# A change to a kernel

A Trainium2 kernel in Tile. Each change is traced through the code before it is run; then its result is given, and at the end why.

## The reference

~~~python
import jax, jax.numpy as jnp
from jax import lax
import numpy as np
D_MODEL = 1024
BATCH = 1
SEQ = 2048
DEPTH = 1
N_ATTN_HEADS = 8
HEAD_DIM = 64
ATTN_WIDTH = N_ATTN_HEADS * HEAD_DIM
DILATED_PATTERNS = ((128, 1), (512, 4), (2048, 16))
SPAN = 128
MAX_DILATION = 16
PAD_MULT = MAX_DILATION * SPAN
LRU_WIDTH = D_MODEL // 2
N_LRU_BLOCKS = 8
LRU_BLOCK = LRU_WIDTH // N_LRU_BLOCKS
CONV_WIDTH = 4
LRU_C = 8.0
MIX_WIDTH = ATTN_WIDTH + LRU_WIDTH
IN_WIDTH = 3 * ATTN_WIDTH + 2 * LRU_WIDTH
D_FF = 4 * D_MODEL
NORM_EPS = 1e-6
kernel_name = "hybrid_dilated_attn_rglru_block"
def rms_norm(x, g):
    xf = x.astype(jnp.float32)
    y = xf * lax.rsqrt(jnp.mean(xf * xf, axis=-1, keepdims=True) + NORM_EPS)
    return (y * g.astype(jnp.float32)).astype(x.dtype)
def dilated_branch(q, k, v, window, dilation):
    b, sp, h, dh = q.shape
    span = window // dilation
    nb = sp // (dilation * span)
    def split(t):
        return t.reshape(b, nb, span, dilation, h, dh).transpose(0, 3, 4, 1, 2, 5)
    def with_prev(t):
        prev = jnp.pad(t, ((0, 0), (0, 0), (0, 0), (1, 0), (0, 0), (0, 0)))[:, :, :, :-1]
        return jnp.concatenate([prev, t], axis=4)
    qb = split(q)
    kb = with_prev(split(k))
    vb = with_prev(split(v))
    s = jnp.einsum('bchnqd,bchnkd->bchnqk', qb, kb,
                   preferred_element_type=jnp.float32) * (HEAD_DIM ** -0.5)
    qi = jnp.arange(span)[:, None]
    kj = jnp.arange(2 * span)[None, :]
    dist = span + qi - kj
    blk = jnp.arange(nb)[:, None, None]
    valid = (dist >= 0) & (dist <= span) & ((blk > 0) | (kj >= span))
    s = jnp.where(valid, s, -jnp.inf)
    mx = jnp.max(s, axis=-1, keepdims=True)
    p = jnp.exp(s - mx)
    den = jnp.sum(p, axis=-1)
    o = jnp.einsum('bchnqk,bchnkd->bchnqd', p, vb.astype(jnp.float32)) / den[..., None]
    lse = mx[..., 0] + jnp.log(den)
    o = o.transpose(0, 3, 4, 1, 2, 5).reshape(b, sp, h, dh)
    lse = lse.transpose(0, 3, 4, 1, 2).reshape(b, sp, h)
    return o, lse
def dilated_attention(q, k, v):
    b, s, h, dh = q.shape
    sp = -(-s // PAD_MULT) * PAD_MULT
    pad = ((0, 0), (0, sp - s), (0, 0), (0, 0))
    qp, kp, vp = jnp.pad(q, pad), jnp.pad(k, pad), jnp.pad(v, pad)
    outs, lses = [], []
    for window, dilation in DILATED_PATTERNS:
        o, l = dilated_branch(qp, kp, vp, window, dilation)
        outs.append(o)
        lses.append(l)
    wts = jax.nn.softmax(jnp.stack(lses, axis=0), axis=0)
    o = jnp.einsum('pbsh,pbshd->bshd', wts, jnp.stack(outs, axis=0))
    return o[:, :s].astype(q.dtype)
def causal_depthwise_conv(x, w, bias):
    c = x.shape[-1]
    y = lax.conv_general_dilated(x, w[:, None, :].astype(x.dtype), window_strides=(1,),
                                 padding=[(CONV_WIDTH - 1, 0)],
                                 dimension_numbers=('NWC', 'WIO', 'NWC'),
                                 feature_group_count=c)
    return y + bias.astype(x.dtype)
def rg_lru(x, w_r, b_r, w_i, b_i, lam):
    b, s, c = x.shape
    xf = x.astype(jnp.float32)
    xb = xf.reshape(b, s, N_LRU_BLOCKS, LRU_BLOCK)
    r = jax.nn.sigmoid(jnp.einsum('bsnc,ncd->bsnd', xb, w_r.astype(jnp.float32)).reshape(b, s, c)
                       + b_r.astype(jnp.float32))
    i = jax.nn.sigmoid(jnp.einsum('bsnc,ncd->bsnd', xb, w_i.astype(jnp.float32)).reshape(b, s, c)
                       + b_i.astype(jnp.float32))
    log_a = -LRU_C * r * jax.nn.softplus(-lam.astype(jnp.float32))
    a = jnp.exp(log_a)
    u = jnp.sqrt(-jnp.expm1(2.0 * log_a)) * (i * xf)
    def combine(left, right):
        a_l, h_l = left
        a_r, h_r = right
        return a_l * a_r, a_r * h_l + h_r
    _, h = lax.associative_scan(combine, (a, u), axis=1)
    return h.astype(x.dtype)
def hybrid_mixer(h, w_in, conv_w, conv_b, w_r, b_r, w_i, b_i, lam, w_out):
    b, s, _ = h.shape
    z = h @ w_in
    q, k, v, xr, gr = jnp.split(
        z, [ATTN_WIDTH, 2 * ATTN_WIDTH, 3 * ATTN_WIDTH, 3 * ATTN_WIDTH + LRU_WIDTH], axis=-1)
    shp = (b, s, N_ATTN_HEADS, HEAD_DIM)
    attn = dilated_attention(q.reshape(shp), k.reshape(shp), v.reshape(shp)).reshape(b, s, ATTN_WIDTH)
    xr = causal_depthwise_conv(xr, conv_w, conv_b)
    rec = rg_lru(xr, w_r, b_r, w_i, b_i, lam) * jax.nn.gelu(gr)
    return jnp.concatenate([attn.astype(h.dtype), rec.astype(h.dtype)], axis=-1) @ w_out
def squared_relu_mlp(h, w1, w2):
    a = jax.nn.relu(h @ w1)
    return (a * a) @ w2
def setup_inputs(seed: int = 0) -> dict:
    key = jax.random.key(seed)
    ks = jax.random.split(key, 20)
    f32 = jnp.float32
    def gain(k):
        return 1.0 + 0.05 * jax.random.normal(k, (DEPTH, D_MODEL), f32)
    u = jax.random.uniform(ks[10], (DEPTH, LRU_WIDTH), f32, 0.9, 0.999)
    a0 = u ** (1.0 / LRU_C)
    lru_lambda = jnp.log(a0) - jnp.log1p(-a0)
    return {
        "x": jax.random.normal(ks[0], (BATCH, SEQ, D_MODEL), f32),
        "mix_norm_pre": gain(ks[1]),
        "mix_norm_post": gain(ks[2]),
        "mlp_norm_pre": gain(ks[3]),
        "mlp_norm_post": gain(ks[4]),
        "w_in": jax.random.normal(ks[5], (DEPTH, D_MODEL, IN_WIDTH), f32) * D_MODEL ** -0.5,
        "conv_w": jax.random.normal(ks[6], (DEPTH, CONV_WIDTH, LRU_WIDTH), f32) * CONV_WIDTH ** -0.5,
        "conv_b": 0.01 * jax.random.normal(ks[7], (DEPTH, LRU_WIDTH), f32),
        "w_rgate": jax.random.normal(ks[8], (DEPTH, N_LRU_BLOCKS, LRU_BLOCK, LRU_BLOCK), f32) * LRU_BLOCK ** -0.5,
        "b_rgate": 0.01 * jax.random.normal(ks[9], (DEPTH, LRU_WIDTH), f32),
        "w_igate": jax.random.normal(ks[11], (DEPTH, N_LRU_BLOCKS, LRU_BLOCK, LRU_BLOCK), f32) * LRU_BLOCK ** -0.5,
        "b_igate": 0.01 * jax.random.normal(ks[12], (DEPTH, LRU_WIDTH), f32),
        "lru_lambda": lru_lambda,
        "w_out": jax.random.normal(ks[13], (DEPTH, MIX_WIDTH, D_MODEL), f32) * MIX_WIDTH ** -0.5,
        "w_ff_in": jax.random.normal(ks[14], (DEPTH, D_MODEL, D_FF), f32) * D_MODEL ** -0.5,
        "w_ff_out": jax.random.normal(ks[15], (DEPTH, D_FF, D_MODEL), f32) * D_FF ** -0.5,
    }
def reference(x, mix_norm_pre, mix_norm_post, mlp_norm_pre, mlp_norm_post, w_in, conv_w, conv_b,
              w_rgate, b_rgate, w_igate, b_igate, lru_lambda, w_out, w_ff_in, w_ff_out):
    for l in range(DEPTH):
        h = rms_norm(x, mix_norm_pre[l])
        m = hybrid_mixer(h, w_in[l], conv_w[l], conv_b[l], w_rgate[l], b_rgate[l],
                         w_igate[l], b_igate[l], lru_lambda[l], w_out[l])
        x = x + rms_norm(m, mix_norm_post[l])
        h = rms_norm(x, mlp_norm_pre[l])
        x = x + rms_norm(squared_relu_mlp(h, w_ff_in[l], w_ff_out[l]), mlp_norm_post[l])
    return x
_drawn_inputs = setup_inputs
def setup_inputs(seed=0):
    import zlib
    import numpy as np
    out = dict(_drawn_inputs(seed))
    spreads = {}
    factors = {'b_rgate': 30.511, 'b_igate': 23.993}
    for name, (base, spread) in spreads.items():
        noise = np.random.default_rng([zlib.crc32(name.encode()), seed]).standard_normal(out[name].shape)
        drawn = base * np.exp(spread * noise) if base else spread * noise
        out[name] = __import__('jax').numpy.asarray(drawn.astype(out[name].dtype))
    for name, factor in factors.items():
        out[name] = (out[name] * factor).astype(out[name].dtype)
    return out
~~~

## The kernel

This version passes the check below. Parts that the changes do not touch are left out, as marked.

~~~python
import collections
import contextlib
import numpy as np
import concourse.bass as bass
import concourse.tile as tile
from concourse import mybir
F32 = mybir.dt.float32
F32R = mybir.dt.float32r
AF = mybir.ActivationFunctionType
ALU = mybir.AluOpType
PSUM = bass.MemoryType.PSUM
DRAM = bass.MemoryType.DRAM
P = 128
S = 2048
D = 1024
KT = D // P
TB = 512
NTB = S // TB
HD = 64
NP = 4
NQ = S // P
DFF = 4096
HT = 1024
FT = DFF // P
FC = 2
NC = 4
MR = P // NC
NBH = HT // TB
NQH = HT // P
SQ2PI = 0.7978845608028654
EPS = 1e-6
NEG = -1.0e30
def f32(ap):
    return ap.bitcast(F32)
def by_residue(ap):
    return ap.rearrange("p (c m) -> p c m", c=NC)
def in_time(ap):
    return ap.rearrange("p (m c) -> p c m", c=NC)
def split(nc, hi, lo, src, lo_eng=None):
    return (nc.scalar.copy(out=hi, in_=src),
            (lo_eng or nc.vector).tensor_tensor(out=lo, in0=src, in1=f32(hi), op=ALU.subtract))
def rsqrt_mean(nc, pool, ss, k, name, eps, e=None):
# ... lines 43 to 58 left out
    else:
        v.tensor_scalar(out=t, in0=t, scalar1=1.5, scalar2=None, op0=ALU.add)
        v.tensor_tensor(out=r, in0=t, in1=r0, op=ALU.mult)
    return r
def sumsq(nc, p, acc, src, name):
    junk = p.tile([P, src.shape[-1]], mybir.dt.bfloat16, tag="junk", bufs=1, name=f"junk_{name}")
    nc.scalar.activation(out=junk, in_=src, func=AF.Square, accum_out=acc)
# ... lines 66 to 80 stand in the diff
        for half in range(2):
            k0 = half * (KT // 2)
            raw = (px or self.pa).tile([P, KT // 2, P], F32, tag="wraw", bufs=6 if px else 2, name=f"wraw{hf}_{ct}_{half}")
            nc.sync.dma_start(out=raw, in_=self.w_in[ct, :, k0:k0 + KT // 2, :])
            split(nc, hi[:, k0:k0 + KT // 2, :], lo[:, k0:k0 + KT // 2, :], raw, lo_eng=lo_eng or self.lo)
        return hi, lo
# ... lines 87 to 89 left out
        lo = p.tile([P, KT, P], F32R, tag="wL", bufs=4, name=f"wL0_{ct}")
        raws = [p.tile([P, KT // 2, P], F32, tag="wraw", bufs=6, name=f"wraw0_{ct}_{i}") for i in range(2)]
        jobs = list(START)
# ... lines 93 to 100 left out
    def load_norm(self, tb, px=None):
# ... lines 102 to 111 left out
                    t = self.pa.tile([P, TB], F32, tag="t512", bufs=3, name=f"xn{tb}_{j}_{i}")
# ... lines 113 to 116 left out
        self.norm[tb] = rsqrt_mean(nc, p, ss[:, 0, :], n, f"x{tb}", self.cst["eps"], nc.gpsimd if px else None)
    def load_x(self, tb, px=None, also=None):
        nc, p = self.nc, self.p
        cs = slice(tb * TB, (tb + 1) * TB)
# ... lines 121 to 143 left out
    def spread_norm(self, tb):
        nc, p, r = self.nc, self.p, self.norm[tb]
        pbc = self.bank("X", f"pbc{tb}")
        for j in range(TB // P):
            dg = self.pa.tile([P, P], F32, tag="dg", bufs=2, name=f"dg{tb}_{j}")
            nc.vector.tensor_scalar(out=dg, in0=self.cst["ident"], scalar1=r[:, j:j + 1], scalar2=None, op0=ALU.mult)
            nc.tensor.matmul(pbc[:, j * P:(j + 1) * P], self.cst["ones"], dg, start=True, stop=True)
        bcast = p.tile([P, TB], F32, tag="bc", bufs=2, name=f"bc{tb}")
        nc.scalar.copy(out=bcast, in_=pbc)
        self.bc[tb % NBH] = bcast
    def product(self, hf, ct, w, b, tag="P"):
        hi, lo = w
        pe = self.nc.tensor
        z = self.bank(tag, f"z{hf}_{ct}_{b}")
        for k in range(KT):
            hh, hl = self.h[b][k]
# ... lines 160 to 206 stand in the diff
        self.cw = p.tile([P, 4, 4], F32, tag="cw", name="cw")
        nc.gpsimd.dma_start(out=self.cw, in_=conv_w)
        vec = self.vec = {}
        for nm, a in (("cb", conv_b), ("br", b_r), ("bi", b_i), ("lam", lam)):
            vec[nm] = p.tile([P, 4], F32, tag=f"vec_{nm}", name=f"vec_{nm}")
            nc.gpsimd.dma_start(out=vec[nm], in_=a)
        self.bd = {}
# ... lines 214 to 218 left out
        nl, ab, e, q, q2, hs = [p.tile([P, 4], F32, tag=f"sp{i}", name=f"sp{i}") for i in range(6)]
# ... lines 220 to 231 left out
        v.scalar_tensor_tensor(out=hs, in0=hs, scalar=2.0, in1=nl, op0=ALU.mult, op1=ALU.add)
        self.ncs = p.tile([P, 4], F32, tag="ncs", name="ncs")
        self.pcs = p.tile([P, 4], F32, tag="pcs", name="pcs")
        v.tensor_scalar(out=self.ncs, in0=hs, scalar1=-4.0, scalar2=None, op0=ALU.mult)
# ... lines 236 to 297 stand in the diff
    nc = tc.nc
    v, s, g, pe = nc.vector, nc.scalar, nc.gpsimd, nc.tensor
    ident = cst["ident"]
    NK = (hf + 1) * HT
    NX = 2 * (hf + 1)
    mask_a = p.tile([P, 2 * P], F32, tag="mask_a", name=f"mask_a{hf}")
    nc.sync.dma_start(out=mask_a, in_=mask_a_d)
    mask_b = p.tile([P, NX * P], F32, tag="mask_b", name=f"mask_b{hf}")
# ... lines 306 to 320 left out
        tags, bufs, n = (("thA", "tlA"), 1, n) if part == "A" else (("thB", "tlB"), 2, n)
# ... lines 322 to 324 left out
        s.copy(out=t, in_=o[HD:P, :])
        v.tensor_tensor(out=dst, in0=o[0:HD, :].rearrange(pat, **kw), in1=t.rearrange(pat, **kw), op=ALU.add)
    def softmax_rows(st, u, cols, sp, sm, parts, mask, name):
# ... lines 328 to 335 left out
            mx = st[:, 0, u, cols[0]:cols[0] + len(parts)]
        v.tensor_scalar(out=neg, in0=mx, scalar1=-1.0, scalar2=None, op0=ALU.mult)
        def exps(parts=list(parts)):
# ... lines 339 to 347 stand in the diff
        qs = pw.tile([P, HT], F32R, tag="w", bufs=WB, name=f"qs{n_}") if hf else p.tile([P, HT], F32R, tag="qs", bufs=2, name=f"qs{n_}")
        if px:
            kh, kl = [px.tile([P, NK], F32R, tag="r", bufs=4, name=f"k{x}{n_}") for x in "hl"]
# ... lines 351 to 353 left out
        qa = (pw or p).tile([P, HT], F32R, tag="w" if hf else "qa", bufs=WB if hf else 1, name=f"qa{n_}")
        yield qs, kh, kl, vb, qa
        nc.sync.dma_start(out=f32(qs), in_=f32(scr["q"][hf][pr][u].rearrange("a c t -> c a t")))
# ... lines 357 to 364 stand in the diff
                nc.sync.dma_start(out=f32(t[:, x * HT:(x + 1) * HT]), in_=f32(twice(scr["k"][x][pr][u, a])))
                yield
        for x in range(hf + 1):
            if x:
# ... lines 369 to 376 stand in the diff
        na = pj.tile([P, HT], F32, tag="na", bufs=1 + hf, name=f"na{n_}")
        nb = pj.tile([P, HT], F32, tag="nb", bufs=1 + hf, name=f"nb{n_}")
        return st, na, nb
    def values_a(pr):
        n_ = f"{hf}_{pr}"
        va = p.tile([P, NQH + hf, 2 * P], F32R, tag="va", bufs=1, name=f"va{n_}")
        if hf:
            nc.sync.dma_start(out=f32(va[:, 0, :]), in_=f32(scr["v"][0][pr][TB:HT, :].rearrange("(c n m) d -> c m n d", c=NC, m=MR)[:, :, 3]))
        for c in range(NC):
            cs = slice(c * MR, (c + 1) * MR)
            for i in range(NBH):
                t0 = i * TB + c * P
                (g if hf else nc.sync).dma_start(out=f32(va[cs, hf + 4 * i:hf + 4 * i + 4, :]),
                                                 in_=f32(scr["v"][hf][pr][t0:t0 + P, :].rearrange("(n m) d -> m n d", m=MR)))
        return va
    def units(pr):
        env = {}
# ... lines 394 to 401 stand in the diff
                if u not in env:
                    env["l", u] = head_loads(pr, u)
                    env[u] = next(env["l", u])
                for _ in env["l", u]:
                    if not rest:
# ... lines 407 to 449 left out
            def values():
                th, tl = loc["p"]
                o = bank("o", f"oA{n_}_{b}")
                keys = [(4 * b + j, (2 * j + 1) * P, min(2 * j + 3, 8) * P) for j in (0, 2, 1, 3)]
                keys.insert(2, (4 * b - 1, 0, P))
                keys = [k for k in keys if k[0] + hf >= 0]
                for i, (kb, c0, c1) in enumerate(keys):
                    j = c0 // (2 * P)
                    dst = o[:, j * P:j * P + c1 - c0]
                    for x in (th, tl):
                        pe.matmul(dst, env["va"][:, kb + hf, ud], x[:, c0:c1], start=(i == 0 and x is th),
                                  stop=(i == len(keys) - 1 and x is tl))
                fold(runs(env["na"])[row, b], o, "p (n c m) -> p n c m", c=NC, m=MR)
# ... lines 463 to 519 left out
        todo = []
        for u in range(2):
            todo += [part_a(u, b) for b in range(NBH)] + [part_b(u, c) for c in range(NC)]
        def ending():
            return join(pr, env["st"], env["na"], env["nb"])
        return todo, ending, [head(u) for u in range(2)]
    def join(pr, st, na, nb):
# ... lines 527 to 560 left out
        def weights(b):
            cc = (pw or p).tile([P, 2, TB], F32, tag="w" if hf else "co", bufs=WB if hf else 1, name=f"co{hf}_{pr}_{b}")
            for i in range(2):
                for u in range(2):
# ... lines 565 to 572 stand in the diff
                yield
                weights(b)
                if hf and not amid:
                    weights(1)
                for _ in range(5 if amid else 0):
                    yield
            cc = ccs[b]
            e.tensor_tensor(out=na[:, cs], in0=na[:, cs], in1=cc[:, 0], op=ALU.mult)
            if amid:
                yield
            e.tensor_tensor(out=nb[:, cs], in0=nb[:, cs], in1=cc[:, 1], op=ALU.mult)
            if amid:
# ... lines 585 to 604 stand in the diff
GB = 6
SB = 4
BANKS = {"P": 2, "X": 1, "B": 2, "T": 2, "O": 1}
RINGS = {"A": "PPX", "C": "TTO"}
class Shared:
    def __init__(self, pg, bank):
        self.pg, self.bank = pg, bank
    def r(self, name, shape=(P, 4, TB)):
        return self.px.tile(list(shape), F32, tag="r", bufs=RB, name=name)
    def w(self, name, shape=(P, D)):
        return self.px.tile(list(shape), F32, tag="w", bufs=WB, name=name)
    def pair(self, name, shape):
        return [self.pg.tile(list(shape), F32R, tag=f"f{x}", bufs=GB, name=f"{name}{x}") for x in "HL"]
    def s(self, name, shape, dt=F32):
        return self.pg.tile(list(shape), dt, tag="s", bufs=SB, name=name)
def split_there(nc, hi, lo, lo_eng=None):
# ... lines 621 to 623 left out
    wo = {}
    for k in reversed(order):
        wo[k] = [p.tile([P, D], F32R, tag=f"wo{x}{k}", name=f"wo{x}{hf}_{k}") for x in "HL"]
    for k in order:
        hi, lo = wo[k]
# ... lines 629 to 636 left out
    def __init__(self, nc, p, name, bufs=4):
        self.nc, self.st = nc, p.tile([P, 7], F32, tag="nm", bufs=bufs, name=f"nm_{name}")
        self.first, self.second = self.st[:, 0:1], self.st[:, 1:2]
# ... lines 640 to 654 left out
    for g0 in range(0, KT, 4):
        n = f"{hf}_{t}_{g0}"
        hi, lo = sh.pair(f"m{n}", (P, 4, P))
        k0 = order[g0]
# ... lines 659 to 665 left out
        self.nc, self.sh, self.p, self.scr, self.hf, self.wo, self.order, self.x = tc.nc, sh, p, scr, hf, wo, order, x
        self.ahead = self.load(0)
        self.gb = []
        for n, src in (("2", g2), ("3", g3)):
# ... lines 670 to 672 left out
    def product(self, t, i, mx):
        pe, order = self.nc.tensor, self.order
        o = self.sh.bank("AC"[i], f"m{self.hf}_{t}_{i}")
        ds = slice(i * TB, (i + 1) * TB)
        for k in order:
            (mh, ml), (wh, wl) = mx[k], self.wo[k]
            pe.matmul(o, mh, wh[:, ds], start=(k == order[0]), stop=False)
            pe.matmul(o, mh, wl[:, ds], start=False, stop=False)
            pe.matmul(o, ml, wh[:, ds], start=False, stop=(k == order[-1]))
        return o
    def load(self, t):
        tt = self.hf * NQH + t
        xt = self.sh.w(f"xt{tt}")
        self.nc.sync.dma_start(out=xt, in_=self.x[tt * P:(tt + 1) * P, :])
        return xt
    def finish(self, t, m):
        nc, sh = self.nc, self.sh
# ... lines 690 to 696 left out
        x2 = sh.w(f"x2_{tt}")
        s.activation(out=x2[:, half[0]], in_=m[0], func=AF.Square, accum_out=n1.first)
        n1.half()
        last = s.activation(out=x2[:, half[1]], in_=m[1], func=AF.Square, accum_out=n1.second)
# ... lines 701 to 708 left out
        self.stored = nc.gpsimd.dma_start(out=self.scr["x2"][tt], in_=x2)
# ... lines 710 to 730 left out
        self.nc, self.sh, self.hf, self.H = nc, sh, hf, {}
# ... lines 732 to 737 left out
    def split(self, b, src, cs, e=None):
        return split(self.nc, self.H[b][0][:, :, cs], self.H[b][1][:, :, cs], src[:, :, cs], lo_eng=e)
# ... lines 740 to 742 left out
        th, c = divmod(t, TB // P)
        cs = slice(c * P, (c + 1) * P)
# ... lines 745 to 763 left out
        (b11, t3), (b21, _) = self.R
# ... lines 765 to 767 left out
        (t2, _), (t4, b22) = self.R
# ... lines 769 to 787 left out
        def load(f):
            if hf and j < 2:
                return None, None
            t = place[j] if f == 0 and j < 2 else sh.w(f"w1r{n}_{f}", (P, KT, P))
            nc.sync.dma_start(out=t, in_=w1[2 * j + f])
            return t[:, 0:KH], t[:, KH:KT]
# ... lines 794 to 803 left out
        def product(o, m, start):
            hi, lo = f[m]
            bh, bl = H[RIGHT[m]]
            for k in range(KH):
                pe.matmul(o, hi[:, k], bh[:, k], start=start and k == 0, stop=False, skip_group_check=True)
                pe.matmul(o, hi[:, k], bl[:, k], start=False, stop=False, skip_group_check=True)
                pe.matmul(o, lo[:, k], bh[:, k], start=False, stop=k == KH - 1, skip_group_check=True)
# ... lines 811 to 843 left out
        s.copy(out=z11, in_=a)
# ... lines 845 to 848 left out
        s.copy(out=z12, in_=a)
# ... lines 850 to 852 left out
        s.copy(out=z22, in_=a)
# ... lines 854 to 879 left out
    todo = list(range(NJ))
# ... lines 881 to 891 left out
def mlp_out(tc, sh, p, cst, scr, hf, w2, g4, out):
# ... lines 893 to 899 left out
    left, right = slice(0, TB), slice(TB, D)
    def factors(m, j):
        parts = load(m, j)
        for hi, lo in parts:
# ... lines 904 to 909 left out
        for x, src in (("a", scr["a"][hf][j][:, SCR[m]]),
                       ("b", scr["w2"][j][:, plain[m]] if m in plain else scr["b"][j][:, SCR_B[m]])):
# ... lines 912 to 921 left out
    def product(o, t, j, fs, fresh):
        ah, al, bh, bl = fs
        ts = slice(t * P, (t + 1) * P)
        pe.matmul(o, ah[:, ts], bh, start=fresh and j == 0, stop=False, skip_group_check=True)
        pe.matmul(o, ah[:, ts], bl, start=False, stop=False, skip_group_check=True)
        pe.matmul(o, al[:, ts], bh, start=False, stop=j == NJ - 1, skip_group_check=True)
    def take(m, t, o):
        lo, hi = y[t], y[n4 + t]
        dst = {1: lo[:, left], 2: lo[:, left], 6: hi[:, left], 4: hi[:, left], 7: hi[:, right], 5: hi[:, right],
               3: lo[:, right]}[m]
# ... lines 932 to 936 left out
        g4b.append(p.tile([P, D], F32, tag="g4b", name=f"g4b{hf}"))
# ... lines 938 to 940 left out
        x2 = sh.w(f"x2e{tt}")
# ... lines 942 to 971 left out
        x2 = load_x2(tt)
# ... lines 973 to 987 left out
        made, jobs = {}, []
# ... lines 989 to 1026 left out
    ahead = [factors(order[0], j) for j in range(3)]
    yield
    for m, then in zip(order, (*order[1:], None)):
# ... lines 1030 to 1036 left out
        last = m == order[-1]
# ... lines 1038 to 1054 left out
        for t in range(n4):
            if last:
                for j in range(NJ // 2, NJ):
                    product(o[t], t, j, fs[j - NJ // 2], fresh)
                    yield
                finish_right(t, o[t], *ends[t])
                continue
            take(m, t, o[t])
# ... lines 1063 to 1075 stand in the diff
    for pr in range(NP):
        parts, ending, load = units(pr)
        todo += [[*x, None] for x in parts]
        todo[-1][-1] = ending
# ... lines 1080 to 1086 stand in the diff
        fill(2, f())
    for k, (_, turn, values, ending) in enumerate(todo):
        ahead = todo[k + 1][0] if k + 1 < len(todo) else [lambda: None] * 2
        early = k % n < 4 and loads
# ... lines 1091 to 1108 stand in the diff
LEAD = 4
NJ = FT // 2
KH = KT // 2
ORDER2 = (1, 6, 5, 3, 2, 7, 4), (1, 2, 6, 7, 5, 4, 3)
START = ((0, 0, 2), (1, 2, 4), (3, 4, 8))
def trunk(tc, x, xT, g1, g2, g3, g4, w_in, conv_w, conv_b, w_r, b_r, w_i, b_i, lam, w_out, w1, w2,
# ... lines 1115 to 1117 left out
    def sb(name, side):
        return tc.tile_pool(name=name, bufs=1, side=side, reuse_waits="tile")
# ... lines 1120 to 1123 left out
        tc.tile_pool(name="cst", bufs=1, side="left") as c,
        tc.tile_pool(name="scr", bufs=1, space=DRAM) as d,
    ):
        cst = {}
        cst["ident"] = c.tile([P, P], F32, name="ident")
# ... lines 1129 to 1140 left out
        scr = {
            "q": halves([2, 2, HD, HT], F32R, NP, "q"),
            "k": halves([2, 2, HD, HT], F32R, NP, "k"),
            "v": halves([HT, 2 * P], F32R, NP, "v"),
            "co": halves([2, 2, HT], F32, NP, "co"),
            "mix": [d.tile([KT, P, HT], F32, name=f"smix{hf}") for hf in range(2)],
            "x2": [d.tile([P, D], F32, name=f"sx2{i}") for i in range(S // P)],
# ... lines 1148 to 1153 left out
        per = contextlib.ExitStack()
        banks = per.enter_context(pp("banks", "left"))
        turn = collections.Counter()
        def bank(tag, name):
            if tag in RINGS:
                turn[tag] += 1
                tag = RINGS[tag][turn[tag] % 3 - 1]
            return banks.tile([P, TB], F32, tag=tag, bufs=BANKS[tag], name=name)
        wst = contextlib.ExitStack()
        def load_wo(hf, between=lambda: None):
            return load_w_out(tc, wst.enter_context(sb(f"wo{hf}", "right")), scr["wout"], hf, order, cst, between)
        with contextlib.ExitStack() as st:
# ... lines 1166 to 1171 left out
            with sb("x0", "right") as px:
# ... lines 1173 to 1176 left out
                w[17] = pj.load_w(0, 17, nc.gpsimd, px)
                pj.spread_norm(0)
                pj.load_x(1, px)
                pj.load_norm(1, px)
                pj.spread_norm(1)
# ... lines 1182 to 1224 stand in the diff
            with contextlib.ExitStack() as st:
                F = Factors(nc, sh, hf, st.enter_context(sb(f"hA{hf}", "left")))
                h2 = {}
                po = st.enter_context(sb(f"op{hf}", "left"))
                with contextlib.nullcontext():
                    place = [po.tile([P, 4, TB], F32, name="place1")] if hf else [
# ... lines 1231 to 1244 left out
                    F.tiles(st.enter_context(sb(f"hB{hf}", "right")), F.LATE)
# ... lines 1246 to 1267 left out
        with per, tc.manual_schedule(engines={mybir.EngineType.PE}):
            end = half(0, wo, ready)
            with sb("y0", "left") as p:
                rest = mlp_out(tc, sh, p, cst, scr, 0, w2, g4, out)
                next(rest)
                run_all(end)
# ... lines 1274 to 1280 stand in the diff
                    ready = [mix_columns(nc, sh, scr, 1, order, t) for t in range(2)]
            end = half(1, wo, ready)
            with sb("y1", "left") as p:
                rest = mlp_out(tc, sh, p, cst, scr, 1, w2, g4, out)
# ... lines 1285 to 1295 stand in the diff
    run = np.arange(P).reshape(MR, NC).T.reshape(-1)
    dist = run[:, None] + P - np.concatenate([run, run + P])[None, :]
    mask_a = np.where((dist >= 0) & (dist <= P), 0.0, NEG).astype(np.float32)
    dist = np.arange(P)[:, None] + 3 * P - np.arange(4 * P)[None, :]
    mult = ((dist >= 0) & (dist <= P)) * 1 + ((dist >= 0) & (dist % 4 == 0))
    mask_b = np.where(mult > 0, np.log(np.maximum(mult, 1)), NEG).astype(np.float32)
    i = np.arange(P)[:, None]
    sel = np.concatenate([i // MR == np.arange(NC), i % MR == np.arange(MR)], axis=1).astype(np.float32)
    return np.eye(P, dtype=np.float32), sel, mask_a, mask_b
# ... lines 1305 to 1308 left out
    ident, sel, mask_a, mask_b = _constants()
# ... lines 1310 to 1322 left out
def kernel(**inputs):
# ... lines 1324 to 1327 left out
    for i, a in enumerate(_layout(inputs)):
        a = np.ascontiguousarray(a)
        arrays[f"in_{i}_dram"] = a
        args.append(nc.dram_tensor(f"in_{i}_dram", a.shape, mybir.dt.from_np(a.dtype), kind="ExternalInput").ap())
# ... lines 1332 to 1336 left out
~~~

## The check

Each version is built for the chip and then run in the instruction-level simulator with its race detector on. The run must end, and the outputs must be finite and agree with the reference within bounds. A version can fail by a data race, a semaphore race, a deadlock, NaN or inf, wrong values, a read of memory that it has not written, or a refusal by the build. The simulator fills memory that was never written with NaN and refuses most reads of bytes that still belong to an earlier tile. Tile gives a tile its slot at its first write; tiles of one tag take their slots in the order in which the code first writes them, while other ready work may be reordered; a deadlock over slots is found when the kernel is built.

## Change 1, to the kernel above

~~~diff
--- before.py
+++ after.py
@@ -66,15 +66,11 @@
 class Project:
     def __init__(self, tc, p, pa, pl, bank, cst, scr, x, xT, g1, w_in):
         self.tc, self.nc, self.p, self.pa, self.bank, self.cst, self.scr = tc, tc.nc, p, pa, bank, cst, scr
-        self.x, self.xT, self.w_in, self.pl, self.norm, self.ahead = x, xT, w_in, pl, {}, {}
-        self.h, self.bc, self.lo = [None] * NBH, [None] * NBH, tc.nc.gpsimd
+        self.x, self.xT, self.w_in, self.pl, self.norm = x, xT, w_in, pl, {}
+        self.h, self.bc, self.lo, self.due = [None] * NBH, [None] * NBH, tc.nc.gpsimd, []
         self.g1 = p.tile([P, KT], F32, tag="g1", name="g1_sb")
         self.g1_d = g1
-    def load_ahead(self, hf, ct):
-        self.ahead[hf, ct] = self.load_w(hf, ct)
     def load_w(self, hf, ct, lo_eng=None, px=None):
-        if (hf, ct) in self.ahead:
-            return self.ahead.pop((hf, ct))
         nc, p = self.nc, px or self.p
         hi = p.tile([P, KT, P], F32R, tag="wH", bufs=4 if px else 2, name=f"wH{hf}_{ct}")
         lo = p.tile([P, KT, P], F32R, tag="wL", bufs=4 if px else 2, name=f"wL{hf}_{ct}")
@@ -160,47 +156,72 @@
             pe.matmul(z, hi[:, k, :], hh, start=(k == 0), stop=False)
             pe.matmul(z, hi[:, k, :], hl, start=False, stop=False)
             pe.matmul(z, lo[:, k, :], hh, start=False, stop=(k == KT - 1))
-        return z
-    def qkv(self, hf, pr):
+            yield z
+    def stored(self, kind, hf, pr, b, z):
         nc, p, scr = self.nc, self.p, self.scr
         v, pe = nc.vector, nc.tensor
-        last = hf == 0 and pr == NP - 1
-        steps = [(k, b) for k in range(3) for b in range(NBH)]
-        if last:
-            steps = [(0, 0), (0, 1), (1, 0), (2, 0), (1, 1), (2, 1)]
-        elif hf and pr == FIRST:
-            steps = [(0, 0), (1, 0), (0, 1), (1, 1), (2, 0), (2, 1)]
-        ws = {}
-        for kind, b in steps:
-                ct = 4 * kind + pr
-                if kind not in ws:
-                    ws[kind] = self.load_w(hf, ct)
-                w = ws[kind]
-                cs = slice(b * TB, (b + 1) * TB)
-                z = self.product(hf, ct, w, b)
-                zn = self.pa.tile([P, TB], F32, tag="t512", bufs=3, name=f"zn{hf}_{ct}_{b}")
-                if kind == 0:
-                    v.scalar_tensor_tensor(out=zn, in0=z, scalar=HD ** -0.5, in1=self.bc[b], op0=ALU.mult,
-                                           op1=ALU.mult)
-                else:
-                    v.tensor_tensor(out=zn, in0=z, in1=self.bc[b], op=ALU.mult)
-                if kind < 2:
-                    zh = self.pa.tile([P, TB], F32R, tag="zh", bufs=1, name=f"zh{hf}_{ct}_{b}")
-                    zl = self.pa.tile([P, TB], F32R, tag="zl", bufs=1, name=f"zl{hf}_{ct}_{b}")
-                    self.cst["pool"] = split(nc, zh, zl, zn, lo_eng=self.lo)[1]
-                    dst = scr["q" if kind == 0 else "k"][hf][pr]
-                    for u in range(2):
-                        nc.sync.dma_start(out=f32(dst[u, 0, :, cs]), in_=f32(zh[u * HD:(u + 1) * HD, :]))
-                        nc.sync.dma_start(out=f32(dst[u, 1, :, cs]), in_=f32(zl[u * HD:(u + 1) * HD, :]))
-                else:
-                    pt = self.bank("X", f"vt{hf}_{ct}_{b}")
-                    for j in range(TB // P):
-                        pe.transpose(pt[:, j * P:(j + 1) * P], zn[:, j * P:(j + 1) * P], self.cst["ident"])
-                    ptv = pt.rearrange("p (n h c) -> p n h c", h=2, c=HD)
-                    vs = self.pa.tile([P, TB // P, 2, 2, HD], F32R, tag="vst", bufs=1, name=f"vs{hf}_{ct}_{b}")
-                    split(nc, vs[:, :, :, 0, :], vs[:, :, :, 1, :], ptv)
-                    nc.sync.dma_start(out=f32(scr["v"][hf][pr][cs, :].rearrange("(n p) c -> p n c", p=P)),
-                                      in_=f32(vs.rearrange("p n u a c -> p n (u a c)")))
+        n = f"{hf}_{kind}{pr}_{b}"
+        cs = slice(b * TB, (b + 1) * TB)
+        zn = self.pa.tile([P, TB], F32, tag="t512", bufs=3, name=f"zn{n}")
+        if kind == "q":
+            v.scalar_tensor_tensor(out=zn, in0=z, scalar=HD ** -0.5, in1=self.bc[b], op0=ALU.mult, op1=ALU.mult)
+        else:
+            v.tensor_tensor(out=zn, in0=z, in1=self.bc[b], op=ALU.mult)
+        if kind != "v":
+            zh = self.pa.tile([P, TB], F32R, tag="zh", bufs=1, name=f"zh{n}")
+            zl = self.pa.tile([P, TB], F32R, tag="zl", bufs=1, name=f"zl{n}")
+            self.cst["pool"] = split(nc, zh, zl, zn, lo_eng=self.lo)[1]
+            dst = scr[kind][hf][pr]
+            for u in range(2):
+                nc.sync.dma_start(out=f32(dst[u, 0, :, cs]), in_=f32(zh[u * HD:(u + 1) * HD, :]))
+                nc.sync.dma_start(out=f32(dst[u, 1, :, cs]), in_=f32(zl[u * HD:(u + 1) * HD, :]))
+            return
+        def turned():
+            pt = self.bank("X", f"vt{n}")
+            for j in range(TB // P):
+                pe.transpose(pt[:, j * P:(j + 1) * P], zn[:, j * P:(j + 1) * P], self.cst["ident"])
+            ptv = pt.rearrange("p (n h c) -> p n h c", h=2, c=HD)
+            vs = self.pa.tile([P, TB // P, 2, 2, HD], F32R, tag="vst", bufs=1, name=f"vs{n}")
+            split(nc, vs[:, :, :, 0, :], vs[:, :, :, 1, :], ptv)
+            nc.sync.dma_start(out=f32(scr["v"][hf][pr][cs, :].rearrange("(n p) c -> p n c", p=P)),
+                              in_=f32(vs.rearrange("p n u a c -> p n (u a c)")))
+        self.after(2, turned)
+    def after(self, n, fn):
+        self.due.append([n, fn])
+    def passed(self):
+        for d in self.due:
+            d[0] -= 1
+        now = [d for d in self.due if d[0] <= 0]
+        self.due = [d for d in self.due if d[0] > 0]
+        for _, fn in now:
+            fn()
+    def stream(self, jobs, between):
+        first = {"q": 0, "k": 4, "v": 8, "x": 12, "g": 16}
+        jobs = [(int(t[0]), [(t[i], int(t[i + 1])) for i in range(1, len(t), 2)]) for t in jobs.split()]
+        tiles = [(hf, kind, i) for hf, ts in jobs for kind, i in ts]
+        loaded = {}
+        def load():
+            if tiles:
+                hf, kind, i = tiles.pop(0)
+                loaded[hf, kind, i] = self.load_w(hf, first[kind] + i)
+        load()
+        for hf, ts in jobs:
+            for b in range(NBH):
+                for kind, i in ts:
+                    if b == 0:
+                        load()
+                    between(hf, kind, i, b)
+                    for n, last in enumerate(self.product(hf, first[kind] + i, loaded[hf, kind, i], b)):
+                        self.passed()
+                        if n < KT - 1:
+                            yield
+                    if kind in "qkv":
+                        self.stored(kind, hf, i, b, last)
+                    elif kind == "x":
+                        self.convolved(hf, i, b, last, 7)
+                    else:
+                        self.gated(hf, i, b, last)
+                    yield
     def recurrent_consts(self, conv_w, conv_b, w_r, b_r, w_i, b_i, lam):
         nc, p = self.nc, self.pl
         v, s, g = nc.vector, nc.scalar, nc.gpsimd
@@ -236,62 +257,86 @@
         v.tensor_scalar(out=self.pcs, in0=hs, scalar1=4.0, scalar2=None, op0=ALU.mult)
         for nm in ("br", "bi"):
             v.tensor_scalar(out=vec[nm], in0=vec[nm], scalar1=0.5, scalar2=None, op0=ALU.mult)
+        self.xc = {}
         self.tail = p.tile([P, 4, 3], F32, tag="tail", name="tail")
         v.memset(self.tail, 0.0)
         self.state = p.tile([P, 4], F32, tag="state", name="state")
         v.memset(self.state, 0.0)
-    def recurrent(self, hf, cs, w=None, px=None):
-        w = w or {k + c: self.load_w(hf, k + c, px=px) for c in cs for k in (12, 16)}
+    def recurrent(self, hf, cs, w, px):
+        def whole(steps):
+            for z in steps:
+                pass
+            return z
         for b in range(NBH):
             for c in cs:
-                self.recurrent_block(hf, c, b, w[12 + c], w[16 + c], px)
-    def recurrent_block(self, hf, c, b, wx, wg, px):
-        nc, p, vec = self.nc, px if px and c % 2 else self.pl, self.vec
-        v, s, g, pe = nc.vector, nc.scalar, nc.gpsimd, nc.tensor
+                self.convolved(hf, c, b, whole(self.product(hf, 12 + c, w[12 + c], b, "B")), 0, px)
+                self.gated(hf, c, b, whole(self.product(hf, 16 + c, w[16 + c], b, "T")), px)
+    def convolved(self, hf, c, b, zx, wait, px=None):
+        nc, p = self.nc, px if px and c % 2 else self.pl
+        v, s = nc.vector, nc.scalar
         n = f"{hf}_{c}_{b}"
-        t0 = hf * HT + b * TB
-        zx = self.product(hf, 12 + c, wx, b, "B" if px else "P")
         xr = p.tile([P, TB + 3], F32, tag="xr", bufs=1, name=f"xr{n}")
-        v.tensor_copy(out=xr[:, 0:3], in_=self.tail[:, c, :])
+        s.copy(out=xr[:, 0:3], in_=self.tail[:, c, :])
         v.tensor_tensor(out=in_time(xr[:, 3:TB + 3]), in0=by_residue(zx), in1=by_residue(self.bc[b]), op=ALU.mult)
-        v.tensor_copy(out=self.tail[:, c, :], in_=xr[:, TB:TB + 3])
+        s.copy(out=self.tail[:, c, :], in_=xr[:, TB:TB + 3])
         xc = p.tile([P, TB], F32, tag="xc", bufs=2 if p is self.pl else 1, name=f"xc{n}")
-        self.cst["pool"] = g.tensor_scalar(out=xc, in0=xr[:, 3:TB + 3], scalar1=self.cw[:, c, 3:4],
-                                           scalar2=vec["cb"][:, c:c + 1], op0=ALU.mult, op1=ALU.add)
+        s.activation(out=xc, in_=xr[:, 3:TB + 3], func=AF.Identity, scale=self.cw[:, c, 3:4],
+                     bias=self.vec["cb"][:, c:c + 1])
         for t in (2, 1, 0):
             v.scalar_tensor_tensor(out=xc, in0=xr[:, t:t + TB], scalar=self.cw[:, c, t:t + 1], in1=xc,
                                    op0=ALU.mult, op1=ALU.add)
+        self.xc[c, b] = xc
+        if not wait:
+            self.opened(hf, c, b, p, px)
+        else:
+            self.after(wait, lambda: self.opened(hf, c, b, p, px))
+    def opened(self, hf, c, b, p, px):
+        nc, vec, xc = self.nc, self.vec, self.xc[c, b]
+        v, s, pe = nc.vector, nc.scalar, nc.tensor
+        n = f"{hf}_{c}_{b}"
         pr = self.bank("X", f"pr{n}")
         pe.matmul(pr, self.bd["r"][:, c, :], xc, start=True, stop=True)
-        pi = self.bank("O" if px else "X", f"pi{n}")
-        pe.matmul(pi, self.bd["i"][:, c, :], xc, start=True, stop=True)
         r = p.tile([P, TB], F32, tag="lr", bufs=1, name=f"r{n}")
         s.activation(out=r, in_=pr, func=AF.Tanh, scale=0.5, bias=vec["br"][:, c:c + 1])
-        i = p.tile([P, TB], F32, tag="li", bufs=1, name=f"i{n}")
-        s.activation(out=i, in_=pi, func=AF.Tanh, scale=0.5, bias=vec["bi"][:, c:c + 1])
-        th = p.tile([P, TB], F32, tag="lt", bufs=1, name=f"th{n}")
-        s.activation(out=th, in_=r, func=AF.Tanh, scale=self.pcs[:, c:c + 1], bias=self.pcs[:, c:c + 1])
-        s.activation(out=r, in_=r, func=AF.Exp, scale=self.ncs[:, c:c + 1], bias=self.ncs[:, c:c + 1])
-        a2 = p.tile([P, TB], F32, tag="la", bufs=1, name=f"a2{n}")
-        v.tensor_tensor(out=a2, in0=r, in1=r, op=ALU.mult)
-        v.scalar_tensor_tensor(out=th, in0=a2, scalar=1.0, in1=th, op0=ALU.add, op1=ALU.mult)
-        s.activation(out=th, in_=th, func=AF.Sqrt, scale=0.25)
-        v.scalar_tensor_tensor(out=i, in0=i, scalar=1.0, in1=xc, op0=ALU.add, op1=ALU.mult)
-        v.tensor_tensor(out=i, in0=i, in1=th, op=ALU.mult)
-        v.tensor_tensor_scan(out=xc, data0=r, data1=i, initial=self.state[:, c:c + 1], op0=ALU.mult, op1=ALU.add)
-        v.tensor_copy(out=self.state[:, c:c + 1], in_=xc[:, TB - 1:TB])
-        zg = self.product(hf, 16 + c, wg, b, "T" if px else "P")
+        def rest():
+            pi = self.bank("O" if px else "X", f"pi{n}")
+            pe.matmul(pi, self.bd["i"][:, c, :], xc, start=True, stop=True)
+            i = p.tile([P, TB], F32, tag="li", bufs=1, name=f"i{n}")
+            s.activation(out=i, in_=pi, func=AF.Tanh, scale=0.5, bias=vec["bi"][:, c:c + 1])
+            th = p.tile([P, TB], F32, tag="lt", bufs=1, name=f"th{n}")
+            s.activation(out=th, in_=r, func=AF.Tanh, scale=self.pcs[:, c:c + 1], bias=self.pcs[:, c:c + 1])
+            s.activation(out=r, in_=r, func=AF.Exp, scale=self.ncs[:, c:c + 1], bias=self.ncs[:, c:c + 1])
+            a2 = p.tile([P, TB], F32, tag="la", bufs=1, name=f"a2{n}")
+            s.activation(out=a2, in_=r, func=AF.Square)
+            v.scalar_tensor_tensor(out=th, in0=a2, scalar=1.0, in1=th, op0=ALU.add, op1=ALU.mult)
+            s.activation(out=th, in_=th, func=AF.Sqrt, scale=0.25)
+            v.scalar_tensor_tensor(out=i, in0=i, scalar=1.0, in1=xc, op0=ALU.add, op1=ALU.mult)
+            v.tensor_tensor(out=i, in0=i, in1=th, op=ALU.mult)
+            v.tensor_tensor_scan(out=xc, data0=r, data1=i, initial=self.state[:, c:c + 1], op0=ALU.mult, op1=ALU.add)
+            v.tensor_copy(out=self.state[:, c:c + 1], in_=xc[:, TB - 1:TB])
+        if px:
+            rest()
+        else:
+            self.after(2, rest)
+    def gated(self, hf, c, b, zg, px=None):
+        nc, p, xc = self.nc, px if px and c % 2 else self.pl, self.xc[c, b]
+        v, s = nc.vector, nc.scalar
+        n = f"{hf}_{c}_{b}"
         gr = p.tile([P, TB], F32, tag="gr", bufs=1, name=f"gr{n}")
         v.tensor_tensor(out=gr, in0=zg, in1=self.bc[b], op=ALU.mult)
         ge = p.tile([P, TB], F32, tag="ge", bufs=1, name=f"ge{n}")
-        g.tensor_tensor(out=ge, in0=gr, in1=gr, op=ALU.mult)
-        g.tensor_scalar(out=ge, in0=ge, scalar1=0.044715, scalar2=1.0, op0=ALU.mult, op1=ALU.add)
-        g.tensor_tensor(out=ge, in0=ge, in1=gr, op=ALU.mult)
-        s.activation(out=ge, in_=ge, func=AF.Tanh, scale=SQ2PI)
+        s.activation(out=ge, in_=gr, func=AF.Square)
+        v.scalar_tensor_tensor(out=ge, in0=ge, scalar=1.0 / 0.044715, in1=gr, op0=ALU.add, op1=ALU.mult)
+        s.activation(out=ge, in_=ge, func=AF.Tanh, scale=SQ2PI * 0.044715)
         v.scalar_tensor_tensor(out=ge, in0=ge, scalar=1.0, in1=gr, op0=ALU.add, op1=ALU.mult)
-        v.scalar_tensor_tensor(out=by_residue(ge), in0=by_residue(ge), scalar=0.5, in1=in_time(xc), op0=ALU.mult,
-                               op1=ALU.mult)
-        nc.gpsimd.dma_start(out=scr_cols(self.scr["mix"][hf][4 + c], b), in_=ge)
+        def ends():
+            v.scalar_tensor_tensor(out=by_residue(ge), in0=by_residue(ge), scalar=0.5, in1=in_time(xc), op0=ALU.mult,
+                                   op1=ALU.mult)
+            nc.gpsimd.dma_start(out=scr_cols(self.scr["mix"][hf][4 + c], b), in_=ge)
+        if px:
+            ends()
+        else:
+            self.after(5, ends)
 def scr_cols(t, b):
     return t[:, b * TB:(b + 1) * TB]
 def attention(tc, p, bank, cst, scr, hf, mask_a_d, mask_b_d, pj, pw=None, px=None):
@@ -339,9 +384,7 @@
             for j, (c0, w) in enumerate(parts):
                 s.activation(out=sm[:, c0:c0 + w], in_=sm[:, c0:c0 + w], func=AF.Exp, bias=neg[:, j:j + 1],
                              accum_out=st[:, 1, u, cols[j]:cols[j] + 1])
-        if hf:
-            return exps
-        exps()
+        return exps
     def head_loads(pr, u):
         n_ = f"{hf}_{2 * pr + u}"
         ud = slice(u * P, (u + 1) * P)
@@ -357,8 +400,6 @@
         def by_runs():
             for i in range(NBH):
                 v.tensor_copy(out=qa[:, i * TB:(i + 1) * TB].rearrange("p (n c m) -> p n c m", c=NC, m=MR), in_=runs(qs)[:, i])
-        if not hf:
-            by_runs()
         yield
         for a, t in ((0, kh), (1, kl)):
             for x in range(hf + 1):
@@ -369,8 +410,7 @@
                 yield
             nc.sync.dma_start(out=f32(vb[:, x * NQH:(x + 1) * NQH, :]),
                               in_=f32(scr["v"][x][pr].rearrange("(g p) d -> p g d", p=P)[:, :, ud]))
-        if hf:
-            by_runs()
+        by_runs()
     def pair_loads(pr):
         n_ = f"{hf}_{pr}"
         st = {k: pj.tile([P, 2, 2, NQH], F32, tag=f"st{k}", bufs=2, name=f"st{k}{n_}") for k in "AB"}
@@ -394,8 +434,6 @@
         def pair_env():
             if not env:
                 env["st"], env["na"], env["nb"] = pair_loads(pr)
-                if not hf:
-                    env["va"] = values_a(pr)
         def head(u):
             def get(rest=True):
                 pair_env()
@@ -565,8 +603,8 @@
                     dma(out=cc[u * HD:(u + 1) * HD, i],
                         in_=scr["co"][hf][pr][i, u:u + 1, b * TB:(b + 1) * TB].partition_broadcast(HD))
             ccs.append(cc)
-        amid = hf and pr < NP - 1
-        e = v if amid else g
+        amid = pr < NP - 1
+        e = v if hf and amid else g
         for b in range(NBH):
             cs = slice(b * TB, (b + 1) * TB)
             if len(ccs) == b:
@@ -585,20 +623,7 @@
                 yield
             e.tensor_tensor(out=na[:, cs], in0=na[:, cs], in1=nb[:, cs], op=ALU.add)
             nc.gpsimd.dma_start(out=scr["mix"][hf][pr][:, cs], in_=na[:, cs])
-    def pair(pr):
-        todo, ending, _ = units(pr)
-        for scores, turn, values in todo:
-            if len(turn) == 2:
-                for f, t in zip(scores, turn):
-                    f()
-                    t()
-            else:
-                for f in scores + turn:
-                    f()
-            values()
-        for _ in ending():
-            pass
-    return units if hf else pair
+    return units
 SMB = (3, 4)
 WB = 5
 RB = 4
@@ -1063,13 +1088,15 @@
             if m == 4:
                 for _ in finish(n4 + t):
                     pass
-def interleave(units, rest):
+def interleave(units, rest, begin, gaps, pause=0):
     ends = []
     def fill(n, then=None):
         for i in range(n):
             next(rest, None)
             if i == 0 and then:
                 then()
+        if not n and then:
+            then()
         if ends and next(ends[0], True):
             ends.pop(0)
     todo, loads = [], []
@@ -1080,7 +1107,7 @@
         loads += load
     n = len(todo) // len(loads)
     for _ in range(8):
-        fill(FIRSTFILL // 8)
+        fill(begin // 8)
         loads[0](False)
     loads.pop(0)
     for f in todo[0][0]:
@@ -1091,18 +1118,20 @@
         if early:
             loads[0](False)
         turn[0]()
-        fill(2)
-        fill(2, ahead[0]())
+        fill(gaps[0])
+        fill(gaps[1], ahead[0]())
         if early:
             loads[0](False)
             if k % n == 3:
                 loads.pop(0)
-        turn[1]()
-        fill(2)
-        fill(1 if k + n >= len(todo) else 2 - k % 2, ahead[1]())
+        if len(turn) > 1:
+            turn[1]()
+        fill(gaps[2])
+        fill(gaps[3 + k % 2] if k + n < len(todo) else gaps[5], ahead[1]())
         values()
         if ending:
             ends.append(ending())
+            fill(pause)
     while ends:
         fill(1)
 FIRSTFILL = 32
@@ -1182,43 +1211,38 @@
                 pj.recurrent(0, (0, 1), w, px)
                 pj.load_norm(2, px)
                 pj.load_norm(3, px)
-            products = [(t[0], *map(int, t[1:])) for t in f"{ORDER} {BETWEEN} {LATER}".split() if t[0] in "qr"]
             copies = [(scr["wout"][k], w_out[k]) for k in order]
             for j in range(NJ):
                 copies += [(scr["w2"][j][:, 0], w2[2 * j][:, 0:TB]),
                            (scr["w2"][j][:, 1:3], w2[2 * j + 1].rearrange("p (a d) -> p a d", a=2))]
-            def run(steps):
-                for kind, *arg in [(t[0], *map(int, t[1:])) for t in steps.split()]:
-                    if kind == "q":
-                        pj.qkv(*arg)
-                    elif kind == "r":
-                        pj.recurrent(arg[0], (arg[1],))
-                    elif kind == "a":
-                        attend(*arg)
-                    else:
-                        pj.load_x(*arg)
-                        pj.spread_norm(*arg)
-                    n = 8 if kind == "r" and arg[0] else 1 if len(copies) > 2 * NJ else 0
-                    with tc.issue_after(cst["pool"].ins):
-                        for dst, src in copies[:n]:
-                            nc.gpsimd.dma_start(out=dst, in_=src)
-                    del copies[:n]
-                    if kind in "qr":
-                        products.pop(0)
-                        if products:
-                            nxt, hf, i = products[0]
-                            pj.load_ahead(hf, i if nxt == "q" else 12 + i)
+            def between(hf, kind, i, b):
+                if (hf, kind, i, b) in NEWX:
+                    n = NEWX[hf, kind, i, b]
+                    pj.load_x(n)
+                    pj.spread_norm(n)
+                if "pool" not in cst:
+                    return
+                with tc.issue_after(cst["pool"].ins):
+                    for dst, src in copies[:1 if len(copies) > 2 * NJ else 2]:
+                        nc.gpsimd.dma_start(out=dst, in_=src)
+                del copies[:1 if len(copies) > 2 * NJ else 2]
             place = {"S": ("B", "B"), "pT": ("T", "T"), "o": ("O", "T")}
-            with sb("at0", "right") as pa:
-                attend = attention(tc, pa, lambda k, n: bank(place[k][0], n), cst, scr, 0, mask_a, mask_b, pa)
-                run(ORDER)
-            pg = per.enter_context(sb("g2", "right"))
-            sh = Shared(pg, bank)
-            run(BETWEEN)
-            lst.close()
-            wo = load_wo(0)
-            pj.lo = nc.vector
-            run(LATER)
+            with tc.manual_schedule(engines={mybir.EngineType.PE}):
+                steps = pj.stream(JOBS, between)
+                for _ in range(8 * AHEADJOBS):
+                    next(steps)
+                with sb("at0", "right") as pa:
+                    interleave(attention(tc, pa, lambda k, n: bank(place[k][0], n), cst, scr, 0, mask_a, mask_b, pa), steps,
+                               16, (2, 2, 2, 0, 1, 0), 10)
+                for _ in range(REST):
+                    next(steps)
+                pg = per.enter_context(sb("g2", "right"))
+                sh = Shared(pg, bank)
+                lst.close()
+                wo = load_wo(0)
+                pj.lo = nc.vector
+                for _ in steps:
+                    pass
             ready = [mix_columns(nc, sh, scr, 0, order, t) for t in range(2)]
         sh.px = per.enter_context(sb("px", "left"))
         def half(hf, wo, mx):
@@ -1274,7 +1298,7 @@
                 with sb("at1", "right") as pa:
                     with tc.manual_schedule(engines={mybir.EngineType.Activation, mybir.EngineType.DVE, mybir.EngineType.SP}):
                         interleave(attention(tc, pa, lambda k, n: bank(place[k][1], n), cst, scr, 1, mask_a, mask_b, p,
-                                             sh.px, sh.px), rest)
+                                             sh.px, sh.px), rest, FIRSTFILL, (2, 2, 2, 2, 1, 1))
                 wo = load_wo(1, lambda: [next(rest, None) for _ in range(4)])
                 run_all(rest)
                 with tc.issue_after(cst["load"].ins):
@@ -1285,11 +1309,12 @@
                 next(rest)
                 run_all(end)
                 run_all(rest)
-FIRST = 0
 SH = 2
-ORDER = "q00 r02 q01 a0 r03 q02 a1 q03 x2 x3 a2 q10 a3"
-BETWEEN = "r10 r11 r12 r13"
-LATER = "q11 q12 q13"
+JOBS = ("0q0 0k0 0v0 0x2 0g2 0q1 0k1 0v1 0q2 0k2 0v2 0x3 0q3 0g3 0k3v3 1x0q0 1g0 1k0 1x1 1v0 1g1 1x2 1g2 1x3 1g3 "
+        "1q1 1k1 1v1 1q2 1k2 1v2 1q3 1k3 1v3")
+NEWX = {(0, "k", 3, 1): 2, (1, "x", 0, 0): 3}
+AHEADJOBS = 10
+REST = 0
 def _by_residue(t):
     return t.reshape(NTB, P, NC, -1).transpose(0, 2, 1, 3).reshape(t.shape)
 def _constants():
~~~

### Trace

1. The diff in order.
 - `Project`: `load_ahead` goes; `due` comes.
 - `product` becomes a generator with eight yields (KT = 8).
 - `qkv` becomes `stored`, `after`, `passed`, `stream`. Tags t512, zh, zl, vst, bank X and `scr` q/k/v are unchanged.
 - The recurrent block is split into `convolved`, `opened`, `rest`, `gated`, `ends`, with closures held in `due`. Some Pool and DVE ops move to ACT.
 - Attention: `exps` is always returned, `by_runs` comes last, the `values_a` call leaves `pair_env`, `amid` also holds for hf 0, and `pair` is deleted.
 - `interleave` takes `begin`, `gaps`, `pause`.
 - `trunk`: `stream` and `interleave` run under a PE manual schedule. Constants JOBS, NEWX, AHEADJOBS and REST are new.

2. JOBS parsing. `"0k3v3"` gives hf 0 with (k,3),(v,3); `"1x0q0"` gives (x,0),(q,0). hf 0 has 16 tiles, 32 products, 256 steps. hf 1 has 20 tiles, 40 products, 320 steps. Each product costs 7 yields in the loop and one after, so 8 steps.

3. Weight ring, wH/wL with bufs=2. At v3 with b=0, `load()` fetches (1,x,0) into k3's slot, and k3's b=1 product is still ahead in code. Is that a cycle? PE order is k3 b0, v3 b0, k3 b1, v3 b1, x0. The copies into x0's tile wait for k3 b1, and k3 b1 needs nothing from x0. Only PE is in manual order here, so ACT and Pool can do other work. Acyclic. The same holds for g0 against x0 in `1x0q0`.

4. New x blocks. `NEWX[(0,"k",3,1)] = 2` replaces `h[0]` and `bc[0]` before k3 b1. All b=0 products of hf 0 precede it, and `stored` uses `bc[b]` at once. `(1,"x",0,0)` replaces index 1 after v3 b1. The order holds.

5. Does attention read q/k/v before the stream writes them? Tile orders by code, so steps are counted. `AHEADJOBS` gives 80 steps, 10 products: q0, k0, v0, x2, g2. `begin` adds 16. A unit fills 2+2+2+0 (k even) or +1 (k odd), 13 per two units. Pair 1's first load is at k=6, at 80+16+4+39 = 139 steps (the 4 from the two `fill(2, f())` ahead of the loop); v1's last transpose is due at 128+2 = 130. Pair 2 at k=18 stands at 100+117+10 = 227 against 178. Pair 3 at k=30 stands at 100+195+20 = 315 against 258. All three have their data.

6. `lst.close()` with REST=0: is the recurrence finished? That step takes `lst` to hold `pl`; its opening is left out. hf 1 through g3 ends at 256+176 = 432, and `ends` for g3 b1 comes at 437. Interleave reaches 80+16+4+273+36+40 = 449, plus the closing fills. The last recurrent closure precedes the close.

7. Recurrent tiles. x2 b0 ends; `opened` runs at the 7th pass of x2 b1, `rest` at the 1st pass of g2 b0, `gated` b0 after that product, `ends` at the 5th pass of g2 b1. b1 follows one product later, so `lr`, `li`, `lt`, `la`, `ge` with bufs=1 are finished with in code order. xc has bufs=2: x2's pair in half 1 ends at x3 b0's 5th pass, before x3's first xc write. For `px`, everything runs at once. The ACT forms agree with the old ones: (g² + 1/0.044715)·g·0.044715 = g + 0.044715 g³.

8. na and nb have bufs=1 for hf 0, while `join` of pair 0 runs on into pair 1. The fold at k=12 waits for Pool work in `join`; O has one bank, so the next `o` matmul on PE waits too. The printed remainder of `join` is DMA and Pool ops, with no PE op. Whether a PE op sits after a yield in the earlier part is in left-out lines, so this stays open. Who now sets `env["va"]` for hf 0 is also in left-out lines.

9. What drains `due`? `after(2, turned)` queues the V transpose, its split and the DMA to `scr["v"]`. Only `passed()` runs it, and `passed()` is called only inside `for n, last in enumerate(self.product(...))` in `stream`. For a middle trip, v1 b1, the next job q2 gives the two passes. JOBS ends in `1v3`. There b=0's `turned` runs at the 2nd pass of b=1. After b=1's eighth pass, `stored("v",1,3,1,last)` queues a fresh `[2, turned]`; then `yield`, and both loops end. No pass follows.

10. Does anything drain it later? `stream` has no statement after its loops. `for _ in steps: pass` is followed by `ready = [mix_columns(...)]`. `recurrent` runs products through `whole`, which makes no passes, and it ran earlier. So the DMA into `scr["v"][1][3][512:1024, :]` is never issued. The removed `qkv` made that transpose and store directly.

11. Who reads those rows? In hf 1, pair 3, `head_loads` reads `scr["v"][x][pr]` whole for x=1 into `vb`; `values_a` with i=1 reads t0 = 512 + c·128. These rows have no writer. The DMA brings in never-written DRAM, which the simulator fills with NaN; va and vb are matmul operands, so o, na, mix and the outputs for late tokens become NaN. A zero probability does not mask a NaN.

12. Weighing. The missing last transpose is certain on every schedule; the na ring and `va` questions rest on unseen lines. The forecast is failure from half of V of pair 3 never being stored. The event is a read of unwritten memory, and its likely visible form is NaN, because never-written DRAM is filled with NaN.

Verdict before the run: it produces NaN or inf (chance of passing: 4 in 100).

### Result

The version produced NaN or inf.

~~~text
NonfiniteError: sv1_3_94 has 32768 nan elements, 100%
~~~

## Trying a fix

Steps 9 to 11 found it. `sv1_3_94` is very likely `scr["v"][1][3]`; 32768 elements, 100%, equal the 128 by 256 block that `values_a` reads at i=1. The final `turned` stays in `due`; `stream` must drain that list after its loops, while its pools are open.

~~~diff
--- before.py
+++ after.py
@@ -223,4 +223,6 @@
                         self.gated(hf, i, b, last)
                     yield
+        while self.due:
+            self.passed()
     def recurrent_consts(self, conv_w, conv_b, w_r, b_r, w_i, b_i, lam):
         nc, p = self.nc, self.pl
~~~

After the last yield only the second half of `1v3` is still due. Two calls of `passed` run its transposes, split and store, inside the PE manual schedule and ahead of the attention of hf 1 in code order, so rows 512 to 1023 get a writer. No tile tag or ring count changes. The recurrent closures ended before `lst.close()`. The remaining risk is wrong values or a race later in hf 1, which the NaN could have hidden; it looks small. Chance of passing: 87 in 100.

The patched version passed the check.

The run confirms that the drain gives those V rows a writer and that the check finds no race or wrong value behind the NaN; the patched version was not run on a chip. The patch cures the fault: the missing transposes, split and store are now issued. It gives up no part of the change, since the countdown still defers every other closure, and the printed code shows no second place to mend. "Very likely" rests on the tile's name, which is built in left-out lines; the run supports it, since the drain adds a writer to those rows alone and the NaN is gone.

## Why change 1 failed

The rule that decides the case: a closure released by a countdown is emitted only if enough later passes follow it, so whatever is still queued after the last pass needs a drain. It comes from `passed()` and its only caller before the patch, together with the check's NaN fill of unwritten memory. The old `qkv` was protected because it made the transpose and store inline. A chip is harmed too, since attention would read whatever those DRAM rows held; what they would hold there was not observed.

The trace in hindsight. Steps 9 to 11 decided it: the pass count, the missing drain and the unwritten rows.

Step 11's NaN in the outputs is not what was reported: the check stopped on the NaN in `sv1_3`. Step 6 rested on the assumption that `lst` holds `pl`. Step 8 left open whether the `na` ring can block and who sets `env["va"]`; what would settle both is in left-out lines. Those lines are the same in the patched version, which passes, so neither fails this check; that says nothing about a chip.

To carry over. When inline work becomes closures released by a countdown, run the countdown past the last item of the job list and check that something drains what is still queued before its results are read.
